# A change to a kernel

A Trainium2 kernel in raw Bass. Each change is traced through the code before it is run; then its result is given, and at the end why.

## The inputs

From the reference program:

~~~python
D_MODEL = 1024
BATCH = 1
SEQ = 1024
DEPTH = 2
N_HEADS_A = 8
HEAD_DIM_A = 64
ROT_DIM = HEAD_DIM_A // 4
ROPE_THETA = 500000.0
DILATED_BRANCHES = ((128, 1), (512, 4), (2048, 16))
N_HEADS_B = 4
DV_B = 128
DK_B = DV_B // 2
GATE_RANK = 16
GATE_TAU = 16.0
GLA_CHUNK = 64
D_SGU = D_MODEL
N_GROUPS_C = 8
GROUP_C = D_SGU // N_GROUPS_C
SGU_CHUNK = 128
D_FF = 2816
CONV_W = 3
A_WIDTH = N_HEADS_A * HEAD_DIM_A
B_QK = N_HEADS_B * DK_B
B_V = N_HEADS_B * DV_B
AB_SPLITS = (A_WIDTH, A_WIDTH, A_WIDTH, B_QK, B_QK, B_V, B_V, GATE_RANK)
W_IN_AB = 3 * A_WIDTH + 2 * B_QK + 2 * B_V + GATE_RANK
NEG = -1e30
EPS = 1e-6
kernel_name = 'hybrid_dilated_gla_sgu_convffn'
_drawn_inputs = setup_inputs
def setup_inputs(seed: int = 0) -> dict:
    key = jax.random.key(seed)
    ks = jax.random.split(key, 24)
    f32 = jnp.float32
    n_even = (DEPTH + 1) // 2
    n_odd = DEPTH // 2
    out_scale = (2 * DEPTH) ** -0.5
    def normal(k, shape, scale):
        return jax.random.normal(k, shape, f32) * scale
    def gain(k, shape):
        return 1.0 + 0.02 * jax.random.normal(k, shape, f32)
    x = normal(ks[0], (BATCH, SEQ, D_MODEL), 1.0)
    positions = (jnp.arange(SEQ, dtype=jnp.int32)[None, :]
                 + jax.random.randint(ks[1], (BATCH, 1), 0, 4096, dtype=jnp.int32))
    return {
        'x': x,
        'positions': positions,
        'norm_mix': gain(ks[2], (DEPTH, D_MODEL)),
        'norm_ffn': gain(ks[3], (DEPTH, D_MODEL)),
        'w_in_ab': normal(ks[4], (n_even, D_MODEL, W_IN_AB), D_MODEL ** -0.5),
        'w_gate_up': normal(ks[5], (n_even, GATE_RANK, B_QK), GATE_RANK ** -0.5),
        'b_gate_up': normal(ks[6], (n_even, B_QK), 0.1),
        'g_out_b': gain(ks[7], (n_even, DV_B)),
        'w_out_ab': normal(ks[8], (n_even, D_MODEL, D_MODEL), D_MODEL ** -0.5 * out_scale),
        'w_in_c': normal(ks[9], (n_odd, D_MODEL, 2 * D_SGU), D_MODEL ** -0.5),
        'g_sgu': gain(ks[10], (n_odd, D_SGU)),
        'w_spatial': normal(ks[11], (n_odd, N_GROUPS_C, SGU_CHUNK, SGU_CHUNK), SGU_CHUNK ** -0.5),
        'b_spatial': 1.0 + normal(ks[12], (n_odd, N_GROUPS_C, SGU_CHUNK), 0.05),
        'w_out_c': normal(ks[13], (n_odd, D_SGU, D_MODEL), D_SGU ** -0.5 * out_scale),
        'w_up': normal(ks[14], (DEPTH, D_MODEL, 2 * D_FF), D_MODEL ** -0.5),
        'conv_w': normal(ks[15], (DEPTH, CONV_W, 2 * D_FF), CONV_W ** -0.5),
        'conv_b': normal(ks[16], (DEPTH, 2 * D_FF), 0.01),
        'w_down': normal(ks[17], (DEPTH, D_FF, D_MODEL), D_FF ** -0.5 * out_scale),
        'norm_final': gain(ks[18], (D_MODEL,)),
    }
def setup_inputs(seed=0):
    import zlib
    import numpy as np
    out = dict(_drawn_inputs(seed))
    spreads = {}
    factors = {'norm_mix': 4.26,
     'norm_ffn': 5.096,
     'b_gate_up': 5.397,
     'g_out_b': 8.0,
     'g_sgu': 8.0,
     'b_spatial': 3.925,
     'conv_b': 8.0,
     'norm_final': 2.896}
    for name, (base, spread) in spreads.items():
        noise = np.random.default_rng([zlib.crc32(name.encode()), seed]).standard_normal(out[name].shape)
        drawn = base * np.exp(spread * noise) if base else spread * noise
        out[name] = jnp.asarray(drawn.astype(out[name].dtype))
    for name, factor in factors.items():
        out[name] = (out[name] * factor).astype(out[name].dtype)
    return out
~~~

## The kernel

This version passes the check below. Parts that the changes do not touch are left out, as marked.

~~~python
from collections import namedtuple
from contextlib import ExitStack
import numpy as np
import concourse.bass as bass
from concourse import mybir
F32 = mybir.dt.float32
F32R = mybir.dt.float32r
I32 = mybir.dt.int32
U32 = mybir.dt.uint32
ALU = mybir.AluOpType
ACT = mybir.ActivationFunctionType
P = 128
D = 1024
S = 1024
HALF = 512
# ... lines 16 to 63 left out
def build(nc, xT, pos, consts, logmul, gains, wgu, bgu, wgl, w_in, w_out, w_u, w_v, w_outc, wsT, bsp,
          w_up, w_dn, conv, outT):
    with ExitStack() as ctx:
        arena = -(-nc.sbuf_base // 64) * 64
        def sb(name, kb, shape, dt=F32):
            return nc.alloc_sbuf_tensor_at(name, shape, dt, offset=arena + int(kb * 1024))
        def sem(name):
            return ctx.enter_context(nc.semaphore(name))
# ... lines 72 to 77 left out
        rstd = sb("rstd", 168, [P, S])
        sq = sb("sq", 172, [P, 2, S])
        acc = sb("acc", 180, [P, S])
        cst = sb("cst", 200, [P, C_N])
        gain = sb("gain", 202.25, [P, G_N])
        ones = sb("ones", 202.5, [P, P])
        cw = sb("cw", 203, [P, 2, 2 * FT, 4])
        tiny = sb("tiny", 204.5, [P, 64])
        carry = sb("carry", 204.75, [P, 4])
        t_hi = sb("t_hi", 136, [P, 4, 4, HALF], F32R)
        t12_lo = sb("t12_lo", 184, [P, 2, 4, HALF], F32R)
        t34_lo = sb("t34_lo", 104, [P, 4, 2, HALF], F32R)
        t12_raw = sb("t12_raw", 184, [P, 2, 4, HALF])
        t34_raw = [sb("t34_raw0", 72, [P, 2, HALF]), sb("t34_raw1", 88, [P, 2, HALF]), sb("t34_raw2", 76, [P, 2, HALF]),
                   sb("t34_raw3", 104, [P, 2, HALF])]
        xg_top = sb("xg_top", 92, [P, S])
        xg_low = [rstd, rstd, rstd, sb("xg_low3", 120, [P, S])]
        w_sum1 = sb("w_sum1", 128, [P, 4, HALF])
        w_sum = sb("w_sum", 2, [P, 4, 2 * S])[:, :, 0:HALF]
        snap = sb("snap", 34, [P, 3, 2 * S])[:, :, 0:HALF]
        fz = sb("fz", 172, [P, 2, S])
        fs = sb("fs", 180, [P, S])
        gst = sb("gst", 120, [P, 2, S])
        w_pair = [w_raw, sb("w_raw2", 128, [P, 2, S])]
        d_early = [sb(f"d_early{i}", 8 * i, [P, 2, HALF]) for i in range(4)]
        d_ring = [sb(f"d_ring{i}", kb, [P, 2, HALF]) for i, kb in enumerate((44, 48, 52, 56, 168, 172, 176, 180))]
        chain_a = sb("chain_a", 60, [P, NBLK, 2, HALF])
        chain_b = sb("chain_b", 0, [P, NBLK, 2, HALF])
        d_hi = sb("d_hi", 136, [P, 6, 2, HALF], F32R)
        d_lo = [sb(f"d_lo{i}", kb, [P, 2, HALF], F32R) for i, kb in enumerate((184, 188, 192, 196, 160, 164))]
        x_dram = [nc.dram_tensor(f"x_kept{i}", (KT, P, S), F32).ap() for i in range(2)]
        g_dram = [nc.dram_tensor(f"g_kept{i}", (FT, P, S), F32).ap() for i in range(2)]
        oT = sb("oT", 136, [P, KT, S])
        vs = sb("vs", 136, [P, KT, ST, P])
        cz = sb("cz", 184, [P, 2, S])
        bspb = sb("bspb", 192, [P, KT * P])
        wst = sb("wst", 196, [P, KT, P])
        ropeC = sb("ropeC", 184, [P, S])
        ropeS = sb("ropeS", 188, [P, S])
        lmul = sb("lmul", 192, [P, S])
        glT = sb("glT", 196, [P, S])
        scr = [104 + 4 * i for i in range(8)]
        b_k = [sb("b_k0", 88, [P, S]), sb("b_k1", scr[0], [P, S])]
        b_q = [sb("b_q0", 92, [P, S]), sb("b_q1", scr[1], [P, S])]
        b_cum, b_e = sb("b_cum", scr[2], [P, S]), sb("b_e", scr[3], [P, S])
        b_kd, b_qe = sb("b_kd", scr[4], [P, S]), sb("b_qe", scr[5], [P, S])
        b_vn = sb("b_vn", scr[6], [P, ST, 2 * P])
        b_la = sb("b_la", 72, [P, ST, P])
        b_kdn = sb("b_kdn", 76, [P, ST, P])
        b_vt = sb("b_vt", 136, [P, 2, S])
        b_st = sb("b_st", 144, [P, NCH, P])
        b_att = sb("b_att", 172, [P, S])
        b_v = sb("b_v", 180, [P, S])
        wgu_sb = sb("wgu_sb", 205, [P, 256])
        wgl_raw = sb("wgl_raw", 188, [P, KT, 16])
        wgl_both = sb("wgl_both", 206, [P, KT, 48], F32R)
        a_vt = sb("a_vt", 92, [P, S])
        a_vn = [sb("a_vn0", 88, [P, ST, P]), sb("a_vn1", scr[1], [P, ST, P])]
        a_kh = [sb("a_kh0", 72, [P, S], F32R), sb("a_kh1", scr[2], [P, S], F32R)]
        a_qh = [sb("a_qh0", 76, [P, S], F32R), sb("a_qh1", scr[3], [P, S], F32R)]
        a_kl1 = sb("a_kl1", scr[0], [P, S], F32R)
        a_kl = [sb("a_kl0", 140, [P, S], F32R), a_kl1, sb("a_kl2", 196, [P, S], F32R), a_kl1]
        a_ql = [sb("a_ql0", 148, [P, S], F32R), sb("a_ql1", 180, [P, S], F32R)]
        a_sh = [sb("a_sh0", 176, [P, S]), sb("a_sh1", scr[4], [P, S])]
        a_s = sb("a_s", scr[5], [P, 3, S])
        a_pt = sb("a_pt", 172, [P, 2, S])
        a_o = sb("a_o", 205, [P, 2, P])
        pos_i = sb("pos_i", 164, [P, S], I32)
        r_a, r_n, r_r = sb("r_a", 176, [P, S]), sb("r_n", 160, [P, S]), sb("r_r", 164, [P, S])
        ident = cst[:, C_ID:C_ID + P]
        ps = ctx.enter_context(nc.psum_tensor("ps", [P, 8, HALF], F32))
        def slot2(r):
            b = 2 * (r % 4)
            return ps[:, b:b + 2, :].rearrange("p b n -> p (b n)")
        s_cst = sem("gains_loaded")
        s_tab = sem("tables_loaded")
        s_wglr = sem("w_gl_loaded")
        s_cmx = sem("mixer_c_constants_loaded")
        s_x = [sem(f"x_loaded{k}") for k in range(KT)]
        s_wdma = [sem("w_loaded0"), sem("w_loaded1")]
        s_wsplit = sem("w_split")
        s_whi = sem("w_hi_done")
        s_proj = sem("projected")
        s_out = sem("out_stored")
        s_setup = sem("setup_done")
        s_preload = sem("copy_function_loaded")
        Count = namedtuple("Count", "sem first")
        def past(count, n):
            return count.sem, count.first + n
        PER_NORM = {"sq": KT, "acc": KT - 1, "hi": KT, "lo": KT, "sum": 1, "var": 3, "ln": 1, "exp": 1, "rstd": 1}
        Norm = namedtuple("Norm", ("col", *PER_NORM))
        norm_sems = {name: sem("norm_" + name) for name in PER_NORM}
        BY_TILE = ("sq", "acc", "hi", "lo")
        norms = [Norm(col, *(Count(norm_sems[name], (n - (n > 2 and name in BY_TILE)) * per) for name, per in PER_NORM.items()))
                 for n, col in enumerate((G_MIX0, G_FFN0, G_MIX1, G_FFN1, G_FIN))]
        N_B = 0
        N_A = N_B + 6 * NBP
        N_WO = N_A + 3 * NHP
        N_F0 = N_WO + KT
        N_V = N_F0
        N_CU = N_V + 8
        N_WOC = N_CU + KT
        N_F1 = N_WOC + KT
        s_wgl = sem("w_gl_split")
        class Bsem:
            def __init__(self):
                self.ready = sem("b_result_ready")
                self.free = sem("b_result_taken")
                self.silu = sem("b_silu")
                self.gl = sem("b_gl_projected")
                self.glt = sem("b_gl_taken")
                self.min = sem("b_min")
                self.e = sem("b_exp_ln")
                self.la = sem("b_log_decay")
                self.dec = sem("b_decay_steps")
                self.state = sem("b_state")
                self.zero = sem("b_scores_zeroed")
                self.osq = [sem("b_out0_squared"), sem("b_out1_squared")]
                self.oe = [sem("b_out0_ln_exp"), sem("b_out1_ln_exp")]
                self.o = [sem("b_out0_steps"), sem("b_out1_steps")]
        B = Bsem()
        class Asem:
            def __init__(self):
                self.half = sem("a_first_half_projected")
                self.vt = sem("a_v_transposed")
                self.free = sem("a_proj_taken")
                self.vn = sem("a_v_by_position")
# ... lines 205 to 215 left out
        A = Asem()
# ... lines 217 to 310 left out
        class Csem:
            def __init__(self):
# ... lines 313 to 322 left out
                self.free = sem("c_result_taken")
# ... lines 324 to 358 left out
        def _(sp):
# ... lines 360 to 386 left out
            def ffn(F, layer, base, prev):
                def pair(p, s_free, count):
# ... lines 389 to 424 left out
                pair(0, s_wsplit, base)
                for m in range(KT):
                    sp.wait_ge(prev.added, m + 1)
                    sp.dma_start(x_dram[layer][m], x[:, m, :]).then_inc(s_x[m], 16)
                    if m == KT - 2:
                        pair(1, *past(F.wlo, 2))
                pair(2, *past(F.wlo, lows(1, GC)))
                for p in range(FT - 2):
                    if p + 3 < FT:
                        pair(p + 3, *past(F.wlo, lows(p + 1, GD)))
# ... lines 435 to 475 left out
        def _(pool):
            def split(parity, loaded, slot, done, *free):
                pool.wait_ge(s_wdma[parity], loaded)
                for s_free, count in free:
# ... lines 480 to 485 left out
            def plain(n, slot, *free):
                split(n % 2, 16 * (n // 2 + 1), slot, n + 2, *free)
            def looped(n0, i, per, slot, *free):
                split(n0 % 2, i * (8 * per) + 16 * (n0 // 2 + 1), slot, i * per + (n0 + 2), *free)
# ... lines 490 to 576 left out
        def b_out(kind, bp, a=0):
            slot = B_SEQ[b_index(kind, bp, a)][3]
            return ps[:, 2 * slot:2 * slot + 2, :].rearrange("p b n -> p (b n)")
# ... lines 580 to 583 left out
        def b_taken(n):
# ... lines 585 to 587 left out
            return B.free, sum(r[0] != "kv" for r in B_SEQ[:n + 1])
# ... lines 589 to 595 left out
        V0, V1, T0, T1, K0, Q0, K1, Q1 = range(8)
# ... lines 597 to 621 left out
        def _(pe):
# ... lines 623 to 665 left out
            def gate(bp):
# ... lines 667 to 669 left out
                for st in range(ST):
                    ins = pe.matmul(b_out("g", bp)[:, st * P:(st + 1) * P], glT[0:49, st * P:(st + 1) * P],
                                    wgu_sb[0:49, bp * P:(bp + 1) * P], start=True, stop=True)
                ins.then_inc(B.ready, 1)
            def cumulate(bp):
                slot_free("cum", bp)
                pe.wait_ge(B.la, bp + 1)
                for st in range(ST):
                    ins = pe.matmul(b_out("cum", bp)[:, st * P:(st + 1) * P], b_la[:, st, :], cst[:, C_U:C_U + P],
                                    start=True, stop=True)
                ins.then_inc(B.ready, 1)
            def kd_transposes(bp):
                slot_free("kd", bp)
                pe.wait_ge(B.dec, 6 * bp + 2)
                for st in range(ST):
                    ins = pe.transpose(b_out("kd", bp)[:, st * P:(st + 1) * P], b_kd[:, st * P:(st + 1) * P], ident)
                ins.then_inc(B.ready, 1)
            def bv_transposes(bp, h):
                slot_free("vt", bp, h)
                pe.wait_ge(*b_taken(b_index("v", bp, h)))
                for st in range(ST):
                    ins = pe.transpose(b_out("vt", bp, h)[:, st * P:(st + 1) * P], b_vt[:, h, st * P:(st + 1) * P], ident)
# ... lines 692 to 702 left out
            def chunk_scores(bp):
# ... lines 704 to 706 left out
                for st in range(ST):
                    cols = slice(st * P, (st + 1) * P)
                    for h in range(2):
# ... lines 710 to 712 left out
                        if st == ST - 1:
                            ins.then_inc(B.ready, 1)
            def chunk_out(bp):
# ... lines 716 to 719 left out
                for st in range(ST):
                    for h in range(2):
                        pe.matmul(b_out("o", bp, h)[:, st * P:(st + 1) * P], b_vn[:, st, h * P:(h + 1) * P],
                                  (b_att if h == 0 else b_cum)[:, st * P:(st + 1) * P],
                                  start=True, stop=True, skip_group_check=True)
                    for n in (2 * st, 2 * st + 1):
# ... lines 726 to 740 left out
            for k in range(KT + 1):
                if k < KT:
                    gl = ps[0:48, 2:4, :].rearrange("p b n -> p (b n)")
# ... lines 744 to 756 left out
                                  skip_group_check=True)
                    if k == KT - 1:
                        ins = with_high(True)
                    if k == KT - 1:
                        ins.then_inc(B.gl, 1)
                if k == 1:
                    pe.wait_ge(s_wsplit, N_B + 1)
                if k >= 1:
                    wcols = slice((k - 1) * P, k * P)
                    ins = cross(b_out("k", 0), act_hi[:, k - 1, :], act_lo[:, k - 1, :], w_hi[:, 0, wcols],
                                w_lo[:, 0, wcols], k - 1, k == 1, k == KT)
            ins.then_inc(s_proj, 1)
            b_project("q", 0, 0, 5)
            pe.wait_ge(*past(norms[0].var, 1))
            b_project("v", 0, 0)
            gate(0)
            b_project("v", 0, 1)
            cumulate(0)
            b_project("r", 0, 0)
            kd_transposes(0)
            bv_transposes(0, 0)
            bv_transposes(0, 1)
            b_project("r", 0, 1)
            for g in range(3):
                chunk_kv(0, g)
            b_project("k", 1)
            chunk_kv(0, 3)
            chunk_scores(0)
            b_project("q", 1)
            chunk_out(0)
            b_project("v", 1, 0)
            gate(1)
            out_squares(0, 0)
            out_squares(0, 1)
            b_project("v", 1, 1)
            cumulate(1)
            b_project("r", 1, 0)
            kd_transposes(1)
            bv_transposes(1, 0)
            bv_transposes(1, 1)
            b_project("r", 1, 1)
            def half_tile(hp, t, h, bank, k):
                n = N_A + 3 * hp + t
                if k == 0:
                    pe.wait_ge(s_wsplit, n + 1)
                out, cols, wcols = ps[:, bank, :], slice(h * HALF, (h + 1) * HALF), slice(k * P, (k + 1) * P)
                pe.matmul(out, w_hi[:, n % 2, wcols], act_hi[:, k, cols], start=(k == 0), stop=False)
                pe.matmul(out, w_hi[:, n % 2, wcols], act_lo[:, k, cols], start=False, stop=False)
                ins = pe.matmul(out, w_lo[:, n % 2, wcols], act_hi[:, k, cols], start=False, stop=(k == KT - 1))
                if k == KT - 1:
                    ins.then_inc(A.half if h == 0 else s_proj, 1)
            def v_transposes(hp, h):
                pe.wait_ge(A.free, 6 * hp + 1 + h)
                for st in range(4 * h, 4 * h + 4):
                    ins = pe.transpose(ps[:, h, (st % 4) * P:(st % 4 + 1) * P], a_vt[:, st * P:(st + 1) * P], ident)
                ins.then_inc(A.vt, 1)
            def piece(hp, j):
                if j < 16:
                    part, k = j // 8, j % 8
                elif j < 18:
                    part, k = T0 + j - 16, 0
                else:
                    part, k = K0 + (j - 18) // 8, (j - 18) % 8
                if part == V0 or part == V1:
                    if k == 0 and hp:
                        pe.wait_ge(A.free, 6 * hp - 1 + part)
                    half_tile(hp, 0, part, part, k)
                elif part == T0 or part == T1:
                    v_transposes(hp, part - T0)
                elif part == K0 or part == Q0:
                    if k == 0:
                        pe.wait_ge(A.vn, 2 * hp + 1 + part - K0)
                    half_tile(hp, 1 + part - K0, 0, part - K0, k)
                else:
                    if k == 0:
                        pe.wait_ge(A.free, 6 * hp + 3 + part - K1)
                    half_tile(hp, 1 + part - K1, 1, part - K1, k)
            def wo_piece(m, j):
                kk, h = j // 2, j % 2
                k, n = WO_ORDER[kk], N_WO + m
                if j == 0:
                    pe.wait_ge(s_wsplit, n + 1)
                pe.wait_ge(WO.lo, kk + 1)
                out, cols, wcols = ps[:, 2 * m + h, :], slice(h * HALF, (h + 1) * HALF), slice(k * P, (k + 1) * P)
                pe.matmul(out, w_hi[:, n % 2, wcols], act_hi[:, k, cols], start=(kk == 0), stop=False)
                pe.matmul(out, w_hi[:, n % 2, wcols], act_lo[:, k, cols], start=False, stop=False)
                ins = pe.matmul(out, w_lo[:, n % 2, wcols], act_hi[:, k, cols], start=False, stop=(kk == KT - 1))
                if j == 2 * KT - 1:
                    ins.then_inc(s_proj, 1)
            def fill(U, part, parts):
                todo = pieces_of(U)
                for target, j in todo[len(todo) * part // parts:len(todo) * (part + 1) // parts]:
                    piece(target, j)
                mixed = wo_pieces_of(U)
                for j in mixed[len(mixed) * part // parts:len(mixed) * (part + 1) // parts]:
                    wo_piece(0, j)
            def scores(U):
                hp, qt, _ = unit(U)
                keys = (qt + 1) * P
                pe.wait_ge(A.rope, 20 * hp + (10 if qt < 4 else 20))
                if U >= 2:
                    pe.wait_ge(A.max, U)
                for c in range(0, keys, HALF):
                    n = min(HALF, keys - c)
                    for q, k in ((a_qh[hp % 2], a_kh[hp % 2]), (a_qh[hp % 2], a_kl[hp]), (a_ql[hp % 2], a_kh[hp % 2])):
                        for h in range(2):
                            rows = slice(64 * h, 64 * h + 64)
                            ins = pe.matmul(slot2(1 + h)[:, c:c + n], q[rows, qt * P:(qt + 1) * P], k[rows, c:c + n],
# ... lines 865 to 867 left out
            def transposes(U, gi):
# ... lines 869 to 873 left out
                for kt in range(4 * gi, min(4 * gi + 4, qt + 1)):
                    ins = pe.transpose(ps[:, 6, (kt % 4) * P:(kt % 4 + 1) * P], a_s[:, U % 3, kt * P:(kt + 1) * P], ident)
                ins.then_inc(A.pt, 1)
            def values(U):
# ... lines 878 to 883 left out
                for kt in range(qt + 1):
                    ins = pe.matmul(ps[:, 7, (U % 4) * 64:(U % 4 + 1) * 64], a_pt[:, U % 2, kt * P:(kt + 1) * P],
                                    a_vn[hp % 2][:, kt, 64 * h:64 * h + 64], start=(kt == 0), stop=(kt == qt))
                ins.then_inc(A.pv, 1)
            def out_transpose(n):
                pe.wait_ge(A.o, 2 * n + 2)
                pe.transpose(ps[:, 7, 256 + (n % 2) * P:256 + (n % 2 + 1) * P], a_o[:, n % 2, :], ident).then_inc(A.ot, 1)
# ... lines 891 to 937 left out
            def residual(O, base, first):
                for m in range(first, KT):
                    if m >= 4:
                        pe.wait_ge(O.added, m - 3)
                    elif O is WOC:
                        pe.wait_ge(C.free, 13 + m)
# ... lines 944 to 956 left out
            def ffn(F, norm, prev):
# ... lines 958 to 968 left out
                def product(p, i, bank, fresh):
                    slot, half, b = PRODUCTS[i - 1]
                    out = ps[:, bank, :]
# ... lines 972 to 981 left out
                def pair(p):
# ... lines 983 to 1003 left out
                def down(t, m):
# ... lines 1005 to 1008 left out
                    out = ps[:, 4 * (i % 2) + m, :]
# ... lines 1010 to 1018 left out
                for p in range(1, FT):
                    pair(p)
# ... lines 1021 to 1043 left out
            def last_sum(h):
                pe.wait_ge(*past(f1.hacc[h], KT - 1))
                pe.matmul(ps[:, 4 + h, :], ones[:], acc[:, LAST[h]], start=True, stop=True).then_inc(L[h].sum, 1)
            ffn(f0, norms[1], WO)
            def v_tile(half, st, ks=range(KT)):
                n = 8 * half + st
# ... lines 1050 to 1056 left out
                out = ps[:, bank, :]
                for k in ks:
                    i, kk = k // 2, k % 2
                    slot = SLOT[i]
                    if st == 0:
# ... lines 1062 to 1065 left out
                    pcols = slice(st * P, (st + 1) * P)
# ... lines 1067 to 1071 left out
                    elif st == ST - 1 and kk == 1:
                        ins.then_inc(C.slot, 1)
            for k in range(0, KT, 2):
                for st in range(3):
                    v_tile(0, st, (k, k + 1))
            for h in range(2):
                pe.wait_ge(*past(f0.hacc[h], KT - 1))
            for h in range(2):
                ins = pe.matmul(ps[:, 3 + 4 * h, :], ones[:], acc[:, LAST[h]], start=True, stop=True)
# ... lines 1081 to 1083 left out
            pe.wait_ge(*past(norms[2].rstd, 1))
            for st in range(ST):
                ins = pe.matmul(ps[:, 7, st:st + 1], rstd[0:1, st * P:(st + 1) * P], ones[0:1, 0:1], start=True, stop=True)
            ins.then_inc(C.rn, 1)
            for k in range(0, KT, 2):
                for st in range(5, ST):
                    v_tile(0, st, (k, k + 1))
            for k in range(0, KT, 2):
                for st in range(3):
                    v_tile(1, st, (k, k + 1))
            for st in range(3, ST):
                v_tile(1, st)
            def c_u(r, m):
                if r >= 4:
                    pe.wait_ge(C.free, r - 3)
# ... lines 1099 to 1105 left out
            for g in range(KT):
                r = 2 + g
                if r >= 4:
                    pe.wait_ge(C.free, r - 3)
# ... lines 1110 to 1117 left out
        def _(dve):
# ... lines 1119 to 1123 left out
            def norm_refine(norm):
                v, t = sq[:, 0, :], sq[:, 1, :]
                dve.wait_ge(*past(norm.exp, 1))
                dve.scalar_tensor_tensor(t, v, -0.5, rstd[:], ALU.mult, ALU.mult).then_inc(norm.var.sem, 1)
                dve.wait_ge(*past(norm.var, 2))
                dve.tensor_tensor(v, t, rstd[:], ALU.mult).then_inc(norm.var.sem, 1)
                dve.wait_ge(*past(norm.var, 3))
                dve.scalar_tensor_tensor(rstd[:], v, 1.5, rstd[:], ALU.add, ALU.mult).then_inc(norm.rstd.sem, 1)
# ... lines 1132 to 1152 left out
            dve.wait_ge(*past(norms[0].rstd, 1))
            dve.wait_ge(s_rope_v, 1)
            dve.tensor_tensor(glT[0:48, :], ps[0:48, 2:4, :].rearrange("p b n -> p (b n)"), rstd[0:48, :],
# ... lines 1156 to 1171 left out
            def rope_tables():
                dve.wait_ge(s_rope_a, 4)
                step(dve.tensor_tensor(ropeC[:], ropeC[:], rstd[:], ALU.mult))
                step(dve.scalar_tensor_tensor(ropeS[:], ropeS[:], cst[:, C_SGN:C_SGN + 1], rstd[:], ALU.mult, ALU.mult))
# ... lines 1176 to 1182 left out
            def take_kq(kind, bp):
                out = (b_k if kind == "k" else b_q)[bp]
                dve.tensor_tensor(out[:], ready(kind, bp), rstd[:], ALU.mult).then_inc(B.free, 1)
            def take_bv(bp, h):
                if bp:
                    dve.wait_ge(*b_count("vt", bp - 1, 1))
                dve.tensor_tensor(b_vt[:, h, :], ready("v", bp, h), rstd[:], ALU.mult).then_inc(B.free, 1)
            def log_sigmoid(bp):
# ... lines 1191 to 1193 left out
                dve.scalar_tensor_tensor(b_e[:], b_cum[:], 2.0, g, ALU.mult, ALU.subtract).then_inc(B.free, 1)
# ... lines 1195 to 1197 left out
            def decays(bp):
                dve.tensor_copy(b_cum[:], ready("cum", bp)).then_inc(B.free, 1)
# ... lines 1200 to 1206 left out
                if bp:
                    out_step(0, 0, 3)
# ... lines 1209 to 1212 left out
            def take_gate(bp, h):
                dve.tensor_tensor(oT[:, 4 + 2 * bp + h, :], ready("r", bp, h), rstd[:], ALU.mult).then_inc(B.free, 1)
            def take_by_position(bp):
                dve.tensor_copy(b_kdn[:].rearrange("p a b -> p (a b)"), ready("kd", bp)).then_inc(B.free, 1)
                for h in range(2):
                    dve.tensor_copy(b_vn[:, :, h * P:(h + 1) * P], ready("vt", bp, h).rearrange("p (a b) -> p a b", b=P)
                                    ).then_inc(B.free, 1)
# ... lines 1220 to 1236 left out
            def mask_scores(bp, h):
# ... lines 1238 to 1241 left out
                ins.then_inc(B.free, 1)
            def take_bo(bp, h):
                dve.tensor_copy((b_k if h == 0 else b_q)[bp][:], ready("o", bp, h)).then_inc(B.free, 1)
            def out_var(bp, h):
                v = out_variance(h)
                dve.tensor_scalar(v, ready("ss", bp, h), 1.0 / P, EPS, ALU.mult, ALU.add).then_inc(B.free, 1)
            def out_step(bp, h, step):
                v, y, o = out_variance(h), out_guess(bp, h), (b_k if h == 0 else b_q)[bp]
                c0 = 5 * bp
                if step == 0:
                    dve.wait_ge(B.oe[h], 2 * bp + 2)
                    dve.scalar_tensor_tensor(v, v, -0.5, y, ALU.mult, ALU.mult).then_inc(B.o[h], 1)
                    return
                dve.wait_ge(B.o[h], c0 + step)
                if step == 1:
                    dve.tensor_tensor(v, v, y, ALU.mult).then_inc(B.o[h], 1)
                elif step == 2:
                    dve.scalar_tensor_tensor(y, v, 1.5, y, ALU.add, ALU.mult).then_inc(B.o[h], 1)
                elif step == 3:
                    dve.wait_ge(B.osq[h], bp + 1)
                    dve.scalar_tensor_tensor(o[:], o[:], gain[:, G_OUT:G_OUT + 1], y, ALU.mult, ALU.mult).then_inc(B.o[h], 1)
                else:
                    dve.wait_ge(B.silu, 2 * bp + h + 1)
                    r = oT[:, 4 + 2 * bp + h, :]
                    dve.tensor_tensor(r, o[:], r, ALU.mult).then_inc(B.o[h], 1)
            take_kq("k", 0)
            take_kq("q", 0)
            take_bv(0, 0)
            log_sigmoid(0)
            log_decay(0)
            take_bv(0, 1)
            decays(0)
            take_by_position(0)
            take_gate(0, 1)
            for g in range(3):
                scan(0, g)
            take_kq("k", 1)
            scan(0, 3)
            zero_scores(0)
            mask_scores(0, 0)
            mask_scores(0, 1)
            angles()
            take_kq("q", 1)
            take_bo(0, 0)
            take_bo(0, 1)
            reduce_angles()
            take_bv(1, 0)
            log_sigmoid(1)
            out_var(0, 0)
            out_var(0, 1)
            log_decay(1)
            for step_n in range(3):
                out_step(0, 0, step_n)
            for step_n in range(3):
                out_step(0, 1, step_n)
            take_bv(1, 1)
            decays(1)
            take_by_position(1)
# ... lines 1300 to 1309 stand in the diff
                    dve.wait_ge(A.half, 3 * hp + 1)
                    if hp:
                        dve.wait_ge(A.vn, 2 * hp)
                else:
                    dve.wait_ge(s_proj, R_A + 3 * hp + 1)
                dve.tensor_tensor(a_vt[:, cols], ps[:, h, :], rstd[:, cols], ALU.mult).then_inc(A.free, 1)
            def rope(hp, is_q, h, stage):
                cols, n = slice(h * HALF, (h + 1) * HALF), 4 * hp + 2 * h + is_q
                psum = ps[:, is_q, :]
                hi, lo = ((a_qh[hp % 2], a_ql[hp % 2]) if is_q else (a_kh[hp % 2], a_kl[hp]))
                sh, out = a_sh[hp > 0][:, 0:HALF], a_sh[hp > 0][:, HALF:S]
                if stage == 0:
                    if h == 0:
                        dve.wait_ge(A.half, 3 * hp + 2 + is_q)
                    else:
                        dve.wait_ge(s_proj, R_A + 3 * hp + 2 + is_q)
                    if n:
                        dve.wait_ge(A.rope, 5 * n)
                    dve.stream_shuffle(sh, psum, [(j + 8) % 16 if j < 16 else j for j in range(32)]).then_inc(A.rope, 1)
                    dve.tensor_tensor(out, psum, ropeC[:, cols], ALU.mult).then_inc(A.free, 1)
                    dve.wait_ge(A.rope, 5 * n + 1)
                    dve.tensor_tensor(sh, sh, ropeS[:, cols], ALU.mult).then_inc(A.rope, 1)
                    return
                dve.wait_ge(A.free, 6 * hp + 3 + 2 * h + is_q)
                dve.wait_ge(A.rope, 5 * n + 2)
                if stage == 1:
                    dve.tensor_tensor(out, out, sh, ALU.add).then_inc(A.rope, 1)
                    dve.wait_ge(A.rope, 5 * n + 3)
                    dve.tensor_copy(hi[:, cols], out).then_inc(A.rope, 1)
                    return
                dve.wait_ge(A.rope, 5 * n + 4)
                dve.tensor_tensor(lo[:, cols], out, hi[:, cols].bitcast(F32), ALU.subtract).then_inc(A.rope, 1)
            def top(U):
                keys = (unit(U)[1] + 1) * P
                dve.wait_ge(A.s, U + 1)
                if U >= 3:
                    dve.wait_ge(A.pt, groups_before(U - 2))
                if U >= 4:
                    dve.wait_ge(A.e, U - 3)
                dve.tensor_tensor_reduce(a_s[:, U % 3, 0:keys], slot2(1 + U % 2)[:, 0:keys], lmul[:, S - keys:S],
                                         -A_SCALE, 1e30, ALU.add, ALU.min, tiny[:, 8 + U % 4:9 + U % 4]).then_inc(A.max, 1)
            def take_out(U):
                n, h = U // 2, U % 2
                dve.wait_ge(A.e, U + 1)
                rl = tiny[:, 16 + U % 4:17 + U % 4]
                dve.reciprocal(rl, tiny[:, 12 + U % 4:13 + U % 4]).then_inc(A.rl, 1)
                dve.wait_ge(A.rl, U + 1)
                dve.wait_ge(A.pv, U + 1)
                if n >= 2:
                    dve.wait_ge(A.ot, n - 1)
                dve.tensor_scalar(a_o[:, n % 2, 64 * h:64 * h + 64], ps[:, 7, (U % 4) * 64:(U % 4 + 1) * 64], rl, None,
                                  ALU.mult).then_inc(A.o, 1)
            def take_transposed(n):
                dve.wait_ge(A.ot, n + 1)
                qt = n % ST
                dve.tensor_copy(oT[:, n // ST, qt * P:(qt + 1) * P], ps[:, 7, 256 + (n % 2) * P:256 + (n % 2 + 1) * P]
                                ).then_inc(A.of, 1)
            def take_part(hp, part, stages=(0, 1, 2)):
                if part < 2 and 0 in stages:
                    take_v(hp, part)
                for stage in stages:
                    if part >= K0:
                        rope(hp, (part - K0) % 2, (part - K0) // 2, stage)
            def split_low(O, j, k):
                dve.wait_ge(O.hi, j + 1)
                t = oT[:, k, :] if O is WO else vs[:, k, :, :].rearrange("p a b -> p (a b)")
                dve.tensor_tensor(act_lo[:, k, :], t, act_hi[:, k, :].bitcast(F32), ALU.subtract).then_inc(O.lo, 1)
            scan(1, 2)
            take_part(0, V0)
            scan(1, 3)
            zero_scores(1)
# ... lines 1381 to 1387 stand in the diff
            out_var(1, 0)
            out_var(1, 1)
# ... lines 1390 to 1396 stand in the diff
                    take_transposed((U - 3) // 2)
                if U + 2 < UNITS:
                    top(U + 2)
                if U:
                    take_out(U - 1)
                if U > 1:
                    for target, part in parts_of(U - 2):
                        take_part(target, part, (2,))
                if U:
                    for target, part in parts_of(U - 1):
# ... lines 1407 to 1415 stand in the diff
            take_out(UNITS - 1)
            take_transposed(UNITS // 2 - 1)
            split_low(WO, KT - 1, NHP - 1)
            def residual(O, res, norm, F, layer):
                def combine(j):
                    dve.wait_ge(*past(F.xg, 2 * j + 2))
                    b11, b12 = xg_top[:, 0:HALF], xg_top[:, HALF:S]
                    b21, b22 = xg_low[j][:, 0:HALF], xg_low[j][:, HALF:S]
                    if j == 3:
                        dve.wait_ge(s_x[0], 48 + 32 * layer)
                    dve.tensor_tensor(t12_raw[:, 0, j, :], b12, b11, ALU.subtract).then_inc(F.tadd.sem, 1)
                    dve.tensor_tensor(t34_raw[j][:, 0, :], b22, b12, ALU.subtract).then_inc(F.tadd.sem, 1)
                    dve.wait_ge(*past(F.tadd, 4 * j + 1))
                    dve.tensor_tensor(t12_raw[:, 1, j, :], b22, t12_raw[:, 0, j, :], ALU.subtract).then_inc(F.tadd.sem, 1)
                    dve.wait_ge(*past(F.tadd, 4 * j + 3))
                    dve.tensor_tensor(t34_raw[j][:, 1, :], b21, t12_raw[:, 1, j, :], ALU.subtract).then_inc(F.tadd.sem, 1)
                    dve.wait_ge(*past(F.tadd, 4 * j + 4))
                    dve.wait_ge(*past(F.thi, 2 * j + 1))
                    dve.tensor_tensor(t12_lo[:, :, j, :], t12_raw[:, :, j, :], t_hi[:, 0:2, j, :].bitcast(F32), ALU.subtract
                                      ).then_inc(F.tlo.sem, 1)
                def low34(j):
                    if j < 3:
                        dve.wait_ge(s_x[j + 1], 48 + 32 * layer)
                    dve.wait_ge(*past(F.thi, 2 * j + 2))
                    dve.tensor_tensor(t34_lo[:, (j + 1) % 4, :, :], t34_raw[j][:], t_hi[:, 2:4, j, :].bitcast(F32),
                                      ALU.subtract).then_inc(F.tlo.sem, 1)
                for m in range(KT):
                    if O is WO:
                        dve.wait_ge(s_x[m], 32)
                    dve.wait_ge(s_proj, res + m + 1)
                    dve.tensor_tensor(x[:, m, :], x[:, m, :], slot2(m), ALU.add).then_inc(O.added, 1)
                    if 1 <= m < KT - 1:
                        accumulate(norm, m - 1)
                    if 3 <= m < KT - 2:
                        combine(m - 3)
                    if m == KT - 2:
                        for k in range(KT - 1):
                            act_low(norm, k)
                act_low(norm, KT - 1)
                accumulate(norm, KT - 2)
                accumulate(norm, KT - 1)
                combine(3)
                norm_var(norm, slot2(0))
                for j in range(4):
                    low34(j)
                norm_refine(norm)
            residual(WO, R_WO, norms[1], f0, 0)
            def ffn(F, layer, norm, nxt, last):
                def first(t):
                    dve.wait_ge(*past(F.prod, t + 1))
                    dve.tensor_tensor(fz[:, t, :], slot2(2 + t), rstd[:], ALU.mult).then_inc(F.ev.sem, 1)
# ... lines 1467 to 1487 left out
                def finish(p):
                    dve.wait_ge(*past(F.prod, products(p, P4)))
                    dve.tensor_tensor(fz[:, 1, 0:HALF], ps[:, p % 2, :], rstd[:, 0:HALF], ALU.mult).then_inc(F.ev.sem, 1)
# ... lines 1491 to 1494 left out
                def first_pair():
# ... lines 1496 to 1499 left out
                    dve.tensor_tensor(fz[:, 0, 0:HALF], ps[:, 3, :], snap[:, 0, :], ALU.add).then_inc(F.ev.sem, 1)
# ... lines 1501 to 1503 left out
                    dve.tensor_tensor(fz[:, 1, HALF:S], snap[:, 2, :], rstd[:, HALF:S], ALU.mult).then_inc(F.ev.sem, 1)
                    dve.wait_ge(*past(F.prod, products(1, P3)))
                    dve.tensor_tensor(fz[:, 0, HALF:S], ps[:, 2, :], snap[:, 1, :], ALU.add).then_inc(F.ev.sem, 1)
                    dve.wait_ge(*past(F.ev, taken(1, C12)))
                    dve.tensor_tensor(fz[:, 0, :], fz[:, 0, :], rstd[:], ALU.mult).then_inc(F.ev.sem, 1)
                    gate(0)
                def pair(p):
                    dve.wait_ge(*past(F.prod, products(p, P2)))
                    dve.wait_ge(*past(F.snap, 3 * p - 2))
                    dve.tensor_tensor(fz[:, 0, 0:HALF], ps[:, 3, :], snap[:, 0, :], ALU.add).then_inc(F.ev.sem, 1)
# ... lines 1514 to 1518 left out
                    dve.tensor_tensor(fz[:, 1, HALF:S], ps[:, p % 2, :], snap[:, 2, :], ALU.add).then_inc(F.ev.sem, 1)
                    dve.wait_ge(*past(F.ev, taken(p, C22)))
                    dve.tensor_tensor(fz[:, 1, HALF:S], fz[:, 1, HALF:S], rstd[:, HALF:S], ALU.mult).then_inc(F.ev.sem, 1)
# ... lines 1522 to 1524 left out
                    dve.tensor_tensor(fz[:, 0, HALF:S], ps[:, 2, :], snap[:, 1, :], ALU.add).then_inc(F.ev.sem, 1)
                    dve.wait_ge(*past(F.ev, taken(p, C12)))
                    dve.tensor_tensor(fz[:, 0, :], fz[:, 0, :], rstd[:], ALU.mult).then_inc(F.ev.sem, 1)
# ... lines 1528 to 1560 left out
                def add(n):
# ... lines 1562 to 1569 left out
                    dve.tensor_tensor(x[:, m:m + 2, LAST[h]], x[:, m:m + 2, LAST[h]], ps[:, bank:bank + 2, :], op
# ... lines 1571 to 1580 left out
                dve.wait_ge(*past(norm.rstd, 1))
# ... lines 1582 to 1585 left out
                dve.tensor_tensor(snap[:, 2, :], ps[:, 1, :], snap[:, 2, :], ALU.add).then_inc(F.ev.sem, 1)
                first_pair()
                finish(1)
                for p in range(2, FT):
                    pair(p)
# ... lines 1591 to 1623 left out
            dve.tensor_scalar(sq[:, 0, :].rearrange("p (b n) -> p b n", b=2), ps[:, 3:8:4, :], 1.0 / D, EPS, ALU.mult, ALU.add
# ... lines 1625 to 1627 left out
            dve.tensor_copy(tiny[:, 20:28], ps[:, 7, 0:8]).then_inc(C.rnf, 1)
# ... lines 1629 to 1643 left out
            for st in range(ST):
                dve.tensor_scalar(vs[:, :, st, :], vs[:, :, st, :], y8[:, st:st + 1], None, ALU.mult).then_inc(C.vn, 1)
            def c_scale(r, m):
# ... lines 1647 to 1649 left out
                dve.tensor_tensor(cz[:, m % 2, :], slot2(r), rstd[:], ALU.mult).then_inc(C.free, 1)
# ... lines 1651 to 1656 left out
            for g in range(KT):
                r = 2 + g
                dve.wait_ge(C.ready, g + 1)
                dve.scalar_tensor_tensor(vs[:, g, :, :], slot2(r).rearrange("p (a b) -> p a b", b=P),
                                         gain[:, G_SGU + g:G_SGU + g + 1],
                                         bspb[:, None, g * P:(g + 1) * P].to_broadcast([P, ST, P]),
                                         ALU.mult, ALU.add).then_inc(C.free, 1)
            dve.wait_ge(C.free, 10)
# ... lines 1665 to 1676 left out
            def last_add(m):
                dve.wait_ge(*past(f1.dres, m + 1))
                dve.wait_ge(*past(f1.xadd, 9 + m // 2))
                dve.tensor_tensor(x[:, m, LAST[1]], x[:, m, LAST[1]], ps[:, m, :], ALU.add).then_inc(L[1].added, 1)
            def last_var(h):
                dve.wait_ge(L[h].sum, 1)
                dve.tensor_scalar(sq[:, 0, LAST[h]], ps[:, 4 + h, :], 1.0 / D, EPS, ALU.mult, ALU.add).then_inc(L[h].step, 1)
            def last_refine(h):
                v, t, y = sq[:, 0, LAST[h]], sq[:, 1, LAST[h]], rstd[:, LAST[h]]
# ... lines 1686 to 1692 left out
            def last_scale(h, items):
                cols = LAST[h]
                for i in items:
                    k = HALF_TILES[h][i]
                    dve.wait_ge(L[h].gained, i + 1)
                    dve.tensor_tensor(x[:, k, cols], x[:, k, cols], rstd[:, cols], ALU.mult).then_inc(L[h].out, 1)
# ... lines 1699 to 1717 left out
        def _(act):
            def guess(norm):
                act.wait_ge(*past(norm.var, 1))
                act.activation(rstd[:], sq[:, 0, :], ACT.Ln).then_inc(norm.ln.sem, 1)
                act.wait_ge(*past(norm.ln, 1))
                act.activation(rstd[:], rstd[:], ACT.Exp, scale=-0.5).then_inc(norm.exp.sem, 1)
# ... lines 1724 to 1788 left out
            def take_vn(hp, h):
# ... lines 1790 to 1792 left out
                act.activation(a_vn[hp % 2][:, 4 * h:4 * h + 4, :].rearrange("p a b -> p (a b)"), ps[:, h, :], ACT.Copy
# ... lines 1794 to 1802 left out
            def take(U, gi):
# ... lines 1804 to 1807 left out
                act.activation(a_pt[:, U % 2, 4 * gi * P:(4 * gi + n) * P], ps[:, 6, 0:n * P], ACT.Copy).then_inc(A.ptf, 1)
# ... lines 1809 to 1883 left out
            def ffn(F, layer, norm, nxt, last):
# ... lines 1885 to 1896 left out
                def snap_of(p, i, bank, after):
# ... lines 1898 to 1900 left out
                    act.activation(snap[:, i, :], ps[:, bank, :], ACT.Copy).then_inc(F.snap.sem, 1)
# ... lines 1902 to 2011 left out
            for n in range(16):
                half, st = n // 8, n % 8
                act.wait_ge(s_proj, R_V + n + 1)
                vv = vs[:, 4 * half:4 * half + 4, st, :]
                act.activation(vv, ps[:, V_BANKS[n % 6], :].rearrange("p (a b) -> p a b", b=P), ACT.Gelu_apprx_tanh,
                               scale=tiny[:, 20 + st:21 + st]).then_inc(C.vf, 1)
# ... lines 2018 to 2024 left out
            for m in range(KT - 1):
                act.wait_ge(C.free, m + 1 if m < 2 else 8 + m + 1)
# ... lines 2027 to 2031 left out
            act.wait_ge(C.free, 8 + KT)
# ... lines 2033 to 2038 left out
            def last_guess(h):
                y = rstd[:, LAST[h]]
# ... lines 2041 to 2100 left out
~~~

## The check

Each version is built for the chip and then run in the instruction-level simulator with its race detector on. The run must end, and the outputs must be finite and agree with the reference within bounds. A version can fail by a data race, a semaphore race, a deadlock, NaN or inf, wrong values, a read of memory that it has not written, or a refusal by the build. The simulator fills memory that was never written with NaN and refuses most reads of bytes that still belong to an earlier tile.

## Change 1, to the kernel above

~~~diff
--- before.py
+++ after.py
@@ -1300,10 +1300,6 @@
             take_gate(1, 1)
             scan(1, 0)
             scan(1, 1)
-            rope_tables()
-            out_step(0, 0, 4)
-            out_step(0, 1, 3)
-            out_step(0, 1, 4)
             def take_v(hp, h):
                 cols = slice(h * HALF, (h + 1) * HALF)
                 if h == 0:
@@ -1381,7 +1377,11 @@
             take_part(0, V1)
             mask_scores(1, 0)
             mask_scores(1, 1)
+            rope_tables()
             take_part(0, K0)
+            out_step(0, 0, 4)
+            out_step(0, 1, 3)
+            out_step(0, 1, 4)
             take_bo(1, 0)
             take_bo(1, 1)
             take_part(0, Q0)
@@ -1390,7 +1390,7 @@
             take_part(0, K1)
             top(0)
             top(1)
-            take_part(0, Q1)
+            take_part(0, Q1, (0,))
             for U in range(UNITS):
                 hp, u = U // 16, U % 16
                 if U % 2 and U >= 3:
@@ -1407,9 +1407,10 @@
                         take_part(target, part, (1,))
                 for target, part in parts_of(U):
                     take_part(target, part, (0,))
-                if U < 5:
-                    for n in (2 * U, 2 * U + 1):
-                        out_step(1, 1 - n // 5, n % 5)
+                if U < 2:
+                    take_part(0, Q1, (1 + U,))
+                if 2 <= U < 12:
+                    out_step(1, 1 - (U - 2) // 5, (U - 2) % 5)
                 kk = U - 16 * (NHP - 1) - WO_START + 1
                 if 0 <= kk < KT - 1:
                     split_low(WO, kk, WO_ORDER[kk])
~~~

### Trace

1. Hunks.
   - Hunk 1 removes rope_tables and out_step(0,0,4), (0,1,3), (0,1,4) from before take_v.
   - Hunk 2 puts rope_tables before take_part(0, K0) and the three steps after it. They touch ropeC, ropeS, b_k[0], b_q[0], oT, B.o.
   - Hunk 3 leaves only stage 0 of Q1 before the unit loop.
   - Hunk 4 runs stages 1 and 2 of Q1 at U = 0 and 1, and the ten bp=1 steps at U = 2..11.

2. rope_tables. It writes ropeC (184) and ropeS (188) after `dve.wait_ge(s_rope_a, 4)`. The first reader is rope(0,0,0,0), with `ropeC[:, cols]`, which now stands directly behind it. The V parts read only PSUM and rstd and write a_vt, so nothing between needs the tables. `step` is defined in lines left out, so whether it waits before its write or after it cannot be seen. The previous site had at least a take_v wait between the last table write and the first reader. This stays open, but it is not needed for what follows.

3. Do the moved output steps still find their operand? In out_step, `o = (b_k if h == 0 else b_q)[bp]`. For bp=0, h=1 that is b_q0, `sb("b_q0", 92, [P, S])`, KiB 92 to 96. The V result is `a_vt = sb("a_vt", 92, [P, S])`, the same 4 KiB. The order before was: out_step(0,1,3) rewrites b_q0, out_step(0,1,4) reads it into oT, then take_v fills a_vt. The order now is take_v(0,0), take_v(0,1), K0, then out_step(0,1,3). take_v(0,0) waits only on A.half >= 1 and take_v(0,1) on s_proj. Both halves of b_q0 are replaced, so the operand that step 3 would multiply by gain and y is V of branch A.

4. Is that overlap itself unordered? K0 stage 1 waits `A.free, 6*hp + 3 + 2*h + is_q` = 3, past both take_v increments (1 and 2), so the DVE read follows the DVE writes. PE reads a_vt in v_transposes. By the printed structure T0 and T1 precede K0 in `piece`, and the Trainium skill states that matmuls complete in program order. K0's A.half >= 2 therefore places the in-place rewrite after the transposes. This pair is ordered: its fault is the replaced bytes rather than a race.

5. Head 0 uses b_k0 at 88 to 92. a_vn0 is `sb("a_vn0", 88, [P, ST, P])`, the same bytes. take_vn(0,h) on ACT writes a_vn0[:, 4h:4h+4, :], so h=0 covers KiB 88 to 90 and h=1 covers 90 to 92. out_step(0,0,4) reads all of o = b_k0. Formerly it was issued before take_v(0,0), whose A.free 1 leads through the PE transposes to A.vt and take_vn.

6. Order of these pairs now. take_part(0,K0) waits A.half >= 2. That comes from half_tile(0,1,0,0,7), whose k=0 waited A.vn >= 1. So take_vn(0,0) has already overwritten the lower half. take_vn(0,1) needs A.vt 2, which needs A.free 2, already given by take_v(0,1). The next consumer of A.vn >= 2 is Q0, `A.vn, 2*hp + 1 + part - K0` = 2, and DVE does not wait on Q0's half until after out_step. Between K0 and out_step(0,0,4) the waits are B.o[0] >= 4 and B.silu >= 1. Neither follows take_vn(0,1). The ACT write to KiB 90 to 92 and the DVE read of it are unordered.

7. Could ACT hold take_vn until the output is taken? Its lines 1790 to 1792 are left out. A wait there on B.o[0] >= 5 would close a cycle: K0 needs A.vn 1, A.vn needs B.o 5, and B.o 5 stands behind K0. That would be a hang instead. Nothing printed shows such a wait, and the old order needed none beyond the A.free chain.

8. Q1 split. Stage 0 of n=3 leaves B.free alone and raises A.rope to 17. Stage 1 at U=0 gives 19 and stage 2 at U=1 gives 20. scores for qt >= 4 wait on 20. DVE's top(U+2) at U=0 and 1 asks A.s 3 and 4. The order inside `unit` is not printed, so whether an early unit has qt >= 4 cannot be told.

9. bp=1 steps. U = 2..6 gives h=1 steps 0..4 and U = 7..11 gives h=0 steps 0..4, the same ten in the same order. b_k1 and b_q1 share bytes with a_kl1 and a_vn1, and the later finish narrows that margin. parts_of is not printed.

10. Weighing. Step 3 is certain damage. The unordered pair in step 6 is met before it, since out_step(0,0,4) stands ahead of out_step(0,1,3), so a data race on a_vn0 against b_k0 is forecast first. A hang is the alternative if ACT carries an unseen wait.

Verdict before the run: it fails with a data race (chance of passing: 3 in 100).

### Result

The version failed with a data race.

~~~text
RaceCondition: Single-core race (core 0)
READ(b_k0_111) without proper synchronization with prior op WRITE(a_vn0_130) which is Activation instruction #47, but this READ is only synchronized with Activation instructions through #46.
Prior Instruction I-17638 : ACT Activation wait:S[a_v_transposed]>=2 out=[dt.float32@a_vn0_130_set+512:[[1024, 128], [1, 512]]] in=[dt.float32@ps_set+512:[[4096, 128], [1, 512]], 0, 1, 0] func=ActivationFunctionType.Copy  update:S[a_v_by_position]++1
Current Instruction I-14027 : DVE TensorTensor wait:S[b_silu]>=1 out=[dt.float32@oT_102_set+4096:[[8192, 128], [1, 1024]]] in=[dt.float32@b_k0_111_set:[[1024, 128], [1, 1024]], dt.float32@oT_102_set+4096:[[8192, 128], [1, 1024]]] op=AluOpType.mult  update:S[b_out0_steps]++1
~~~

## Why change 1 failed

Another version passed the same check. Against the failing version (the hunks that bear on the fault; one other is left out):

~~~diff
--- before.py
+++ after.py
@@ -131,14 +131,14 @@
         wgu_sb = sb("wgu_sb", 205, [P, 256])
         wgl_raw = sb("wgl_raw", 188, [P, KT, 16])
         wgl_both = sb("wgl_both", 206, [P, KT, 48], F32R)
-        a_vt = sb("a_vt", 92, [P, S])
+        a_vt = [sb("a_vt0", 136, [P, S]), sb("a_vt1", 92, [P, S])]
         a_vn = [sb("a_vn0", 88, [P, ST, P]), sb("a_vn1", scr[1], [P, ST, P])]
         a_kh = [sb("a_kh0", 72, [P, S], F32R), sb("a_kh1", scr[2], [P, S], F32R)]
         a_qh = [sb("a_qh0", 76, [P, S], F32R), sb("a_qh1", scr[3], [P, S], F32R)]
         a_kl1 = sb("a_kl1", scr[0], [P, S], F32R)
         a_kl = [sb("a_kl0", 140, [P, S], F32R), a_kl1, sb("a_kl2", 196, [P, S], F32R), a_kl1]
         a_ql = [sb("a_ql0", 148, [P, S], F32R), sb("a_ql1", 180, [P, S], F32R)]
-        a_sh = [sb("a_sh0", 176, [P, S]), sb("a_sh1", scr[4], [P, S])]
+        a_sh = [sb("a_sh0", 176, [P, S]), sb("a_sh1", scr[4], [P, S]), sb("a_sh2", 136, [P, S])]
         a_s = sb("a_s", scr[5], [P, 3, S])
         a_pt = sb("a_pt", 172, [P, 2, S])
         a_o = sb("a_o", 205, [P, 2, P])
@@ -808,7 +808,7 @@
             def v_transposes(hp, h):
                 pe.wait_ge(A.free, 6 * hp + 1 + h)
                 for st in range(4 * h, 4 * h + 4):
-                    ins = pe.transpose(ps[:, h, (st % 4) * P:(st % 4 + 1) * P], a_vt[:, st * P:(st + 1) * P], ident)
+                    ins = pe.transpose(ps[:, h, (st % 4) * P:(st % 4 + 1) * P], a_vt[hp > 0][:, st * P:(st + 1) * P], ident)
                 ins.then_inc(A.vt, 1)
             def piece(hp, j):
                 if j < 16:
@@ -1308,12 +1308,13 @@
                         dve.wait_ge(A.vn, 2 * hp)
                 else:
                     dve.wait_ge(s_proj, R_A + 3 * hp + 1)
-                dve.tensor_tensor(a_vt[:, cols], ps[:, h, :], rstd[:, cols], ALU.mult).then_inc(A.free, 1)
+                dve.tensor_tensor(a_vt[hp > 0][:, cols], ps[:, h, :], rstd[:, cols], ALU.mult).then_inc(A.free, 1)
             def rope(hp, is_q, h, stage):
                 cols, n = slice(h * HALF, (h + 1) * HALF), 4 * hp + 2 * h + is_q
                 psum = ps[:, is_q, :]
                 hi, lo = ((a_qh[hp % 2], a_ql[hp % 2]) if is_q else (a_kh[hp % 2], a_kl[hp]))
-                sh, out = a_sh[hp > 0][:, 0:HALF], a_sh[hp > 0][:, HALF:S]
+                pair = a_sh[2 if n == 3 else hp > 0]
+                sh, out = pair[:, 0:HALF], pair[:, HALF:S]
                 if stage == 0:
                     if h == 0:
                         dve.wait_ge(A.half, 3 * hp + 2 + is_q)
@@ -1371,6 +1372,7 @@
                 t = oT[:, k, :] if O is WO else vs[:, k, :, :].rearrange("p a b -> p (a b)")
                 dve.tensor_tensor(act_lo[:, k, :], t, act_hi[:, k, :].bitcast(F32), ALU.subtract).then_inc(O.lo, 1)
             scan(1, 2)
+            out_step(0, 0, 4)
             take_part(0, V0)
             scan(1, 3)
             zero_scores(1)
@@ -1379,7 +1381,6 @@
             mask_scores(1, 1)
             rope_tables()
             take_part(0, K0)
-            out_step(0, 0, 4)
             out_step(0, 1, 3)
             out_step(0, 1, 4)
             take_bo(1, 0)
~~~

`a_vn0` and `b_k0` both start at KiB 88 and occupy the same 4 KiB. The change moves `out_step(0, 0, 4)` behind `take_part(0, V0)`, `V1` and `K0`. The two V parts raise `A.free` to 1 and 2. PE then transposes, and ACT copies V into `a_vn0`, the second half after `a_v_transposed` reaches 2. Instruction I-17638 writes offset 512, the upper half. I-14027 is `dve.tensor_tensor(r, o[:], r, ALU.mult)`, with output at `oT` offset 4096 (tile 4), and reads all of `b_k0`. K0's `A.half` >= 2 proves only `A.vn` >= 1, so DVE is synchronized with the first copy (through #46) and not with #47.

The deciding rule comes from the message: an access must be ordered after the earlier write to the same bytes. The skill's overview adds that engines run in parallel and order only through semaphores.

Placing `out_step(0, 0, 4)` before `take_part(0, V0)` cures it. The read now precedes the first `A.free` increment on DVE, and the chain through `v_transposes` and `A.vt` holds ACT back. The pre-change kernel had the same protection.

A chip would be harmed (not run). The lower half is already replaced on every schedule, because K0 waited for the first copy, so the product takes V values even where the second copy is late.

The trace in hindsight. The forecast was right. Step 6 decided it: `A.half` >= 2 implies only `A.vn` >= 1, and the read pairs with `take_vn(0,1)`, exactly the pair in the message. The message settles step 7: the ACT copy had run before `out_step(0, 0, 4)` read `b_k0`, so it is not held for `B.o[0]` >= 5 and the feared cycle is absent. Steps 2, 8 and 9 stayed open on left-out lines.

Step 3's second fault, `a_vt` over `b_q0` at KiB 92, is real (not run). The passing version lacks it: `a_vt0` moves to 136, and `a_vt1` at 92 serves only later head pairs.

Step 8 checked counts but not bytes. `a_sh0` at 176 is `a_pt[:, 1, :]`, so the delayed Q1 stages read scratch that `take` for odd units writes. The repair gives n == 3 `a_sh2`; a likely hazard, not run.

To carry over. When a consumer is moved later on its engine, compare the byte ranges of its operands with every buffer that the work it now follows lets other engines fill, and count which of those writes its waits really cover, half by half.
